# A change to a kernel

A Trainium2 kernel in raw Bass. Each change is traced through the code before it is run; then its result is given, and at the end why.

## The inputs

From the reference program:

~~~python
D_MODEL = 1024
BATCH = 1
SEQ = 512
DEPTH = 1
CHUNK = 64
N_PREV_CHUNKS = 8
BAND_CHUNKS = N_PREV_CHUNKS + 1
N_HEADS = 16
HEAD_DIM = 64
D_ATTN = N_HEADS * HEAD_DIM
D_CONV = D_MODEL
CONV_WIDTH = 3
MAX_REL = 256
D_FF = 4 * D_MODEL
N_BRANCHES = 2
EPS = 1e-6
NEG_INF = -1e30
DEPTH_2 = 2
F32 = jnp.float32
N_MIXERS = 4
GRID_W = 64
MEM_LEN = 256
NORM_EPS = 1e-6
ATT_HEADS = 16
ATT_KV_HEADS = 4
ATT_HEAD_DIM = D_MODEL // ATT_HEADS
ATT_Q_W = ATT_HEADS * ATT_HEAD_DIM
ATT_KV_W = ATT_KV_HEADS * ATT_HEAD_DIM
ROPE_THETA = 10000.0
WINDOW = 128
ATT_BLOCK = 128
NA_ROWS_MAX = 8
NA_COLS = 16
NA_QCOLS = 16
NA_KCOLS = NA_QCOLS + NA_COLS
X_HEADS = 4
X_HEAD_DIM = 128
X_W = X_HEADS * X_HEAD_DIM
HG_KEY_DIM = 128
HG_HEADS = D_MODEL // HG_KEY_DIM
HG_VAL_DIM = D_MODEL // HG_HEADS
HG_W = HG_HEADS * HG_KEY_DIM
HG_CHUNK = 16
SSM_INNER = 2 * D_MODEL
SSM_HEAD_DIM = 64
SSM_HEADS = SSM_INNER // SSM_HEAD_DIM
SSM_GROUPS = 8
SSM_HEADS_PER_GROUP = SSM_HEADS // SSM_GROUPS
def setup_inputs(seed=0):
    out = dict(first_inputs(seed))
    for name, value in second_inputs(seed + 1).items():
        if name != "x":
            out[name + "_2"] = value
    return out
def setup_inputs(seed=0):
    import zlib
    import numpy as np
    out = dict(_drawn_inputs(seed))
    spreads = {}
    factors = {'q_norm_g': 8.0,
     'k_norm_g': 8.0,
     'conv_b': 4.901,
     'b_gate': 8.0,
     'mem_norm_g_2': 4.602,
     'a_sink_2': 8.0,
     'b_lb_logits_2': 60.632,
     'ffn_conv_b_2': 4.283,
     'b_norm_g_2': 8.0}
    for name, (base, spread) in spreads.items():
        noise = np.random.default_rng([zlib.crc32(name.encode()), seed]).standard_normal(out[name].shape)
        drawn = base * np.exp(spread * noise) if base else spread * noise
        out[name] = jnp.asarray(drawn.astype(out[name].dtype))
    for name, factor in factors.items():
        out[name] = (out[name] * factor).astype(out[name].dtype)
    return out
~~~

## The kernel

This version passes the check below. Parts that the changes do not touch are left out, as marked.

~~~python
import itertools
from contextlib import ExitStack
import numpy as np
import concourse.bass as bass
from concourse import mybir
F32 = mybir.dt.float32
F32R = mybir.dt.float32r
ALU = mybir.AluOpType
ACT = mybir.ActivationFunctionType
P = 128
T = 512
D = 1024
DT = D // P
BLOCKS = T // P
EPS = 1e-6
NEG = -1e30
# ... lines 17 to 19 left out
BANKS = 4
HEADS, HEAD_DIM, CHUNK, MAX_REL = 16, 64, 64, 256
# ... lines 22 to 24 left out
P_BUFS = 2 * (LOOK + 1)
# ... lines 26 to 28 left out
X_HEADS = 4
FF2 = 2816 // P
HG_HEADS, HG_CHUNK = 8, 16
CHUNKS = T // HG_CHUNK
BLOCK_CHUNKS = P // HG_CHUNK
TOKENS = ["q0", "q1", "k0", "k1", "v0", "v1"]
WIDE = {"ffn_in0": (4, 5, 6), "ffn_in1": (4, 5, 6), "b_in": (6, 5), "b_out": (4,)}
# ... lines 36 to 59 left out
CONST_W = _at
MASK_COLS = {}
_at = 0
for _name, _n in [(f"{d}{level}", P if level == 0 else P // 2) for d in "fb" for level in range(4)]:
# ... lines 64 to 69 stand in the diff
        self.first_slot, self.first_cb, self.prev = first_slot, first_cb, prev
        self.slots = cbs * kt // SLOT_TILES
        self.lead = name in LEAD
        self.free = None
# ... lines 74 to 79 left out
def place_accumulators(stages, names):
    last, turn = {}, 0
    for name in names:
        st = stages[name]
        st.banks, st.before = [], []
        for c in range(st.cbs):
            extra = BANKS <= c < BANKS + len(WIDE.get(name, ()))
            bank = WIDE[name][c - BANKS] if extra else turn % BANKS
# ... lines 88 to 92 left out
class Order:
    def __init__(self, eng, own):
        self.eng, self.own, self.count, self.last = eng, own, {}, None
    def wait(self):
        if self.last is not None:
            self.eng.wait_ge(*self.last)
    def __call__(self, ins, sem=None):
        sem = self.own if sem is None else sem
# ... lines 101 to 106 left out
class Joined:
    def __init__(self, first, tiles, second):
        self.first, self.tiles, self.second = first, tiles, second
    def __getitem__(self, index):
        _, k, cols = index
        return self.first[:, k, cols] if k < self.tiles else self.second[:, k - self.tiles, cols]
class Unit:
    def __init__(self, q, k, width, bias, scale, sink, v, out_part, out_cols, last, dst, heads_bias=None):
        self.q, self.k, self.width, self.bias, self.scale, self.sink = q, k, width, bias, scale, sink
        self.v, self.out_part, self.out_cols, self.last, self.dst = v, out_part, out_cols, last, dst
        self.heads_bias = heads_bias
def build(nc, stream, x_in, mem_in, consts_in, rope_in, params_in, masks_in, ext_in, out):
# ... lines 119 to 128 left out
    with ExitStack() as ctx:
        def sem(name):
            return ctx.enter_context(nc.semaphore(name))
        KB = 1024
        base = (nc.sbuf_base + 63) // 64 * 64
        def sb(name, shape, offset, dtype=F32):
            return nc.alloc_sbuf_tensor_at(name, [P] + list(shape), dtype, offset=base + offset)
        w_raw = sb("w_raw", [RING, D], 0)
        w_lo = sb("w_lo", [RING, SLOT_TILES, P], 0, F32R)
        w_hi = sb("w_hi", [RING, SLOT_TILES, P], 24 * KB, F32R)
        x_res = sb("x_res", [DT, T], 48 * KB)
        h_hi = sb("h_hi", [DT, T], 64 * KB, F32R)
# ... lines 141 to 148 stand in the diff
        for name, n in [("zero", 1), ("k_g8", 1), ("half_gate_b", 16), ("lower", 16), ("one_less", 16), ("less_one", 16), ("eps_d", 1), ("eps_q", 1),
                        ("eps_v", 1), ("neg_sink", 16), ("neg_max", P_BUFS), ("row_sum", P_BUFS), ("sink_exp", P_BUFS), ("inv_sum", P_BUFS),
                        ("rms_tok", BLOCKS), ("rstd_tok", BLOCKS), ("eps_tok", BLOCKS),
                        ("head_sums", 16), ("head_root", 16), ("head_inv", 16), ("decay_f", CHUNKS), ("decay_b", CHUNKS),
                        ("block_f", BLOCKS), ("block_b", BLOCKS),
                        ("lb_exp", 32), ("root_warm", 1)]:
            small[name] = sb(name, [n], at)
            at += -(-4 * n // 32) * 32
        at = (at + 63) // 64 * 64
        rope = sb("rope", [2, T], at)
        ffn_tmp = sb("ffn_tmp", [2, T], at)
        at += 4 * KB
# ... lines 161 to 164 left out
        def ar(name, shape, kb, dtype=F32):
            return sb(name, shape, arena + int(kb * KB), dtype)
# ... lines 167 to 189 left out
        up_hi, up_lo = Joined(x0_hi, 1, h_hi[:, 1:, :]), Joined(x0_lo, 1, h_lo[:, 1:, :])
        mem = ar("mem", [DT, MEM], 80)
        mem_k = [ar(f"mem_k{i}", [X_HEADS, MEM], 80 + 8 * i) for i in range(2)]
        mem_v = [ar(f"mem_v{i}", [MEM // P, X_HEADS * P], 84 + 8 * i) for i in range(2)]
# ... lines 194 to 200 stand in the diff
        xq = ar("xq", [X_HEADS, T], 48)
        probs2 = ar("probs2", [P_BUFS, T], 56)
        probs2_t = ar("probs2_t", [2, T], 68)
        y_all = sb("y_all", [DT, T], 64 * KB)
        hid_hi = ar("hid_hi", [FF2, T], 0, F32R)
        hid_lo = ar("hid_lo", [FF2, T], 44, F32R)
        hid_tmp = ar("hid_tmp", [FF2, T], 44)
# ... lines 208 to 221 stand in the diff
        end_f, end_b = ar("end_f", [3 * CHUNKS + 2], 93.5), ar("end_b", [3 * CHUNKS + 2], 95.5)
        def const(name, n=P):
            c = CONST_COLS[name]
# ... lines 225 to 229 left out
        ps_s = [ctx.enter_context(nc.psum_tensor(f"ps_s{i}", [P, T], F32)) for i in range(2)]
        ps_t = ctx.enter_context(nc.psum_tensor("ps_t", [P, T], F32))
        ps_o = ctx.enter_context(nc.psum_tensor("ps_o", [P, T], F32))
# ... lines 233 to 312 left out
        hg_k = [sem(f"hg_k{d}") for d in range(2)]
        hg_st = sem("hg_st")
        hg_ket = sem("hg_ket")
        hg_s = sem("hg_s")
        hg_ke = sem("hg_ke")
        hg_u = sem("hg_u")
        hg_chain = sem("hg_chain")
# ... lines 320 to 342 left out
        for layer in range(2):
            for h in range(X_HEADS):
                for t in range(BLOCKS):
                    units_x[layer].append(Unit(
# ... lines 347 to 349 left out
                        dst=o2[:, h + (0 if layer else DT), :]))
# ... lines 351 to 377 left out
        def _(sp):
            sp.dma_start(w_raw[:, 0, :], stream[0]).then_inc(loaded[0], 16)
            for i, part in enumerate(map(slice, X_CUTS[:-1], X_CUTS[1:])):
                sp.dma_start(x_res[:, part, :], x_in[:, part, :]).then_inc(x_loaded[i], 16)
# ... lines 382 to 385 left out
            sp.dma_start(masks_f32[:], masks_in).then_inc(masks_loaded, 16)
# ... lines 387 to 396 left out
        def _(pool):
            def split(slot):
# ... lines 399 to 405 left out
                else:
                    hi_done, first = hi_made, 2 * (slot - len(ACT_SLOTS) * (slot > ACT_SLOTS[0]))
                    for half in (slice(0, D // 2), slice(D // 2, D)):
                        nc.gpsimd.tensor_copy(hi[:, half], raw[:, half]).then_inc(hi_made, 1)
# ... lines 410 to 425 left out
        def _(pe):
# ... lines 427 to 437 left out
            def three_passes(st, ps, s, t, x_hi, x_lo, k, cols, done=1):
# ... lines 439 to 441 left out
                mm = nc.tensor.matmul(ps, lo, x_hi[:, k, 0:cols], start=False, stop=(k == st.kt - 1))
                if t == SLOT_TILES - 1 and done:
                    mm.then_inc(slot_done, done)
# ... lines 445 to 534 left out
            def transpose_v(st, c, src, blocks=BLOCKS):
# ... lines 536 to 538 left out
                for b in range(blocks):
                    mm = nc.tensor.transpose(ps_t[:, b * P:(b + 1) * P], src[:, b * P:(b + 1) * P], const("ident"))
                mm.then_inc(vt_done, 1)
            def scores(units, j):
# ... lines 543 to 548 left out
                for b in range(blocks):
                    cols = slice(b * P, (b + 1) * P)
                    for i, u in enumerate(pair):
                        mm = nc.tensor.matmul(ps_s[i][:, cols], u.q, u.k[:, cols], start=True, stop=True)
                        if b == blocks - 1:
                            mm.then_inc(s_ready, 1)
            def attention(units, p, p_t, also, begun=0):
                u0 = n["unit"]
                def turn(i):
# ... lines 558 to 560 left out
                    src = p[:, (u0 + i) % P_BUFS, :]
                    for b in range(u.width // P):
                        mm = nc.tensor.transpose(ps_t[:, b * P:(b + 1) * P], src[:, b * P:(b + 1) * P], const("ident"))
                    mm.then_inc(pt_made, 1)
                def weigh(j):
# ... lines 566 to 572 left out
                    for b, i in order if rows < P else sorted(order, key=lambda at: at[1]):
                        u = pair[i]
                        mm = nc.tensor.matmul(ps_o[u.out_part:u.out_part + rows, u.out_cols[0]:u.out_cols[1]], u.v[b],
                                              p_t[:, (u0 + 2 * j + i) % 2, b * P:(b + 1) * P],
                                              start=(b == 0), stop=(b == blocks - 1))
                        if b == blocks - 1:
                            mm.then_inc(pv_done, 1)
# ... lines 580 to 595 left out
            def tokens(g, x_hi, x_lo, ready, then):
                st = stages[TOKENS[g]]
                for s in range(st.slots):
                    slot = st.first_slot + s
                    pe.wait_ge(split_made, slot + 1)
                    for b in range(BLOCKS):
# ... lines 602 to 604 left out
                        for half in range(2):
# ... lines 606 to 613 left out
                            mm = nc.tensor.matmul(out_, x_hi[:, k, cols], lo, start=False, stop=(k == st.kt - 1))
                        if b == BLOCKS - 1:
                            mm.then_inc(slot_done, 1)
                        elif s == st.slots - 1:
                            mm.then_inc(tok_made, 1)
                        then(s * BLOCKS + b)
            def first_sums(at):
# ... lines 621 to 624 left out
                if at == 13:
                    take_t(rms_tok_made, 1)
                    pe.wait_ge(rms_ready, 1)
                    for b in range(BLOCKS):
                        mm = nc.tensor.transpose(ps_t[:, b * P:(b + 1) * P], rms[:, b * P:(b + 1) * P], const("ident"))
                    mm.then_inc(rms_turned, 1)
            def turn_tokens(g, at):
                if at in (2, 4, 6, 8):
# ... lines 633 to 636 left out
                    for c in range(BANKS):
                        cols = slice(c * P, (c + 1) * P)
                        mm = nc.tensor.transpose(ps_t[:, cols], qk_tok[:, i % 2, cols], const("ident"))
                    mm.then_inc(qk_turned, 1)
# ... lines 641 to 661 left out
            for half in range(2):
                looped(stages[f"up{half}"], 4, up_hi, up_lo, ready=waits_for(h_ready, n["h"]), then=early_norm)
                looped(stages[f"down{half}"], 4, u_hi, u_lo, ready=waits_for(u_ready, half * HALF))
            n["h"] += DT
            def square_sums(src, last):
                for b in range(BLOCKS):
                    mm = nc.tensor.matmul(ps_t[:, b:b + 1], src[:, b * P:(b + 1) * P], const("ones")[:, 0:1],
# ... lines 669 to 674 left out
            def last_block(st, x_hi, x_lo, sq, then):
# ... lines 676 to 692 left out
                for b in range(BLOCKS):
                    mm = nc.tensor.matmul(ps_o[:, b * P:(b + 1) * P], rstd[:, b:b + 1].to_broadcast([P, P]), const("ident"),
                                          start=True, stop=True)
                mm.then_inc(y_rstd, 1)
# ... lines 697 to 774 left out
            def out_lead(k, done=1):
                pe.wait_ge(o_ready, DT + 12 + k + 1)
                lead_step(stages["b_out"], k, o_hi3, o_lo2, done=done)
            first = X_HEADS * DT
            block_at(st, X_HEADS, h_hi, h_lo)
            summed_norm()
            block_at(st, X_HEADS + 1, h_hi, h_lo)
            block_tiles(st, first + 2 * DT, first + B_IN_CUT[0], h_hi, h_lo)
            pe.wait_ge(st.free, X_HEADS + 2)
            attention(units_x[1], probs2, probs2_t, {
# ... lines 785 to 826 stand in the diff
                    mm = nc.tensor.transpose(ps_t[:, b * P:(b + 1) * P], hg_block_k[d][:, b * P:(b + 1) * P], const("ident"))
                mm.then_inc(hg_ket, 1)
# ... lines 829 to 835 stand in the diff
                    mm = nc.tensor.matmul(bank[:, b * P:(b + 1) * P], [hg_ke_f, hg_ke_b][d][:, src, :], hg_v[:, src, :],
                                          start=True, stop=True)
                mm.then_inc(hg_u, 1)
# ... lines 839 to 842 left out
                n["sq"] += 1
            def head_out(h):
                pe.wait_ge(hg_chain, h + 1)
# ... lines 846 to 852 stand in the diff
                        parts.append((hg_state_b[:, b, :], hg_qb_b[:, cols]))
                    for i, (left, right) in enumerate(parts):
                        mm = nc.tensor.matmul(ps_o[:, cols], left, right, start=(i == 0), stop=(i == len(parts) - 1))
                mm.then_inc(hg_o, 1)
                n["o"] += 1
            v0 = n["v"]
# ... lines 859 to 864 stand in the diff
                    head_out(h - 1)
                transpose_v(st, X_HEADS + 5 * h + 1, hg_in[h % 2][:, 1, :])
                if h == HG_HEADS - 1:
                    head_sum(h - 1)
                head_in(h + 1, 2)
                if 0 < h < HG_HEADS - 1:
# ... lines 871 to 878 left out
                    head_in(1, 4)
                head_scores(h, 1)
                head_keys(h, 1)
# ... lines 882 to 891 stand in the diff
            head_sum(HG_HEADS - 1)
            block_tiles(st, lead_tiles + 4, lead_tiles + early, o_hi3, o_lo2, done=0)
            out_lead(11, done=1 + early // SLOT_TILES)
            block_tiles(st, lead_tiles + early, lead_tiles + st.kt, o_hi3, o_lo2)
            mixer_out(st, o_hi3, stages["ffn_in1"], BANKS + 1)
            conv_mlp(1)
        @block.scalar
        def _(act):
            n = {"sq": 0, "y": 0, "rms": 0, "unit": 0, "rstd": 0, "x": 0, "next": 0}
            def squared(src, cols=T, sq=square):
# ... lines 902 to 904 left out
                nc.scalar.activation(sq[:, n["sq"] % bufs, 0:cols], src, ACT.Square).then_inc(sq_ready, 1)
                n["sq"] += 1
            def post_norm(st, sq=square):
                for i in range(DT):
# ... lines 909 to 912 left out
                    if i < DT - 1:
                        act.wait_ge(st.free, i + 1)
                        src = y_all[:, i, :]
                    else:
                        nc.scalar.activation(small["root_warm"][:], small["eps_d"][:], ACT.Sqrt)
                        act.wait_ge(slot_done, st.made(i))
                        src = banks[st.banks[i]][:]
                    nc.scalar.activation(sq[:, i % 2, :] if i else ps_t[:], src, ACT.Square).then_inc(y_sq, 1)
                n["y"] += 1
                root(n["y"], 1.0 / D, small["eps_d"][:], BLOCKS, summed=y_sum)
            def root(sums, scale, eps, cols=T, dst=rms, summed=sq_used):
# ... lines 924 to 926 left out
                nc.scalar.activation(dst[:, 0:cols], ps_t[:, 0:cols], ACT.Sqrt, scale=scale, bias=eps).then_inc(rms_ready, 1)
                n["rms"] += 1
            def x_half(i, gain, dst=None):
                nc.scalar.activation(h_hi[:, i, :] if dst is None else dst, x_res[:, i, :], ACT.Copy, scale=gain(i)).then_inc(x_hi_made, 1)
            def x_square(i, dst=None):
                if dst is None:
                    if i >= 2:
                        act.wait_ge(x_sq_used, (DT - 1) * (n["x"] // DT) + i - 1)
                    dst = square[:, i % 2, :]
                nc.scalar.activation(dst, x_res[:, i, :], ACT.Square).then_inc(x_sq, 1)
# ... lines 937 to 939 left out
            def attention(units, p, p_t, also, between=None):
# ... lines 941 to 974 left out
                def out_of(j):
                    if units[2 * j + 1].last:
                        act.wait_ge(pv_done, u0 + 2 * j + 2)
                        nc.scalar.activation(units[2 * j + 1].dst, ps_o[:], ACT.Copy).then_inc(o_copied, 1)
# ... lines 979 to 991 left out
            for part, (first, end) in enumerate(zip(X_CUTS[:-1], X_CUTS[1:])):
                act.wait_ge(x_loaded[part], 16)
# ... lines 994 to 1046 left out
            for i in range(2 * HALF):
                t_ = u_tmp[:, i % 2, :]
                act.wait_ge(stages[f"up{i // HALF}"].free, i % HALF + 1)
                nc.scalar.activation(t_, t_, ACT.Square).then_inc(u_squared, 1)
# ... lines 1051 to 1053 left out
                nc.scalar.activation(u_hi[:, i % HALF, :], t_, ACT.Copy).then_inc(u_hi_made, 1)
# ... lines 1055 to 1057 left out
            def gelus(layer):
                for i in range(FF2):
                    act.wait_ge(conv_ready, layer * FF2 + i + 1)
                    t_ = ffn_tmp[:, i % 2, :]
                    nc.scalar.activation(t_, t_, ACT.Gelu_apprx_tanh).then_inc(gelu_ready, 1)
                    act.wait_ge(hid_made, layer * FF2 + i + 1)
                    nc.scalar.activation(hid_hi[:, i, :], t_, ACT.Copy).then_inc(hid_hi_made, 1)
# ... lines 1065 to 1084 left out
            for i in range(10):
                src = q_win[:, i, :] if i < DT else k_win[:, i - DT, :]
# ... lines 1087 to 1119 left out
            def head_act(h, j, func, done):
                if 0 <= h < HG_HEADS:
                    act.wait_ge(st.free, X_HEADS + 5 * h + j + 1)
                    t_ = hg_in[h % 2][:, j, :]
                    nc.scalar.activation(t_, t_, func).then_inc(done, 1)
# ... lines 1125 to 1140 left out
            def head_keys(h, d):
# ... lines 1142 to 1144 left out
                nc.scalar.activation([hg_ke_f, hg_ke_b][d][:].rearrange("p b n -> p (b n)"), ps_t[:], ACT.Copy).then_inc(hg_ke, 1)
            def head_forget(h):
                if h == HG_HEADS:
                    return
                for d, key in enumerate([hg_key_f, hg_key_b]):
                    i = 8 * d + h
                    act.wait_ge(hg_sig, 2 * h + d + 1)
                    if h:
                        act.wait_ge(hg_k[d], h)
                    nc.scalar.activation(key[:], hg_in[h % 2][:, 2 + d, :], ACT.Identity, scale=small["less_one"][:, i:i + 1],
                                         bias=small["one_less"][:, i:i + 1]).then_inc(hg_key[d], 1)
            def head_rest(h, d):
                act.wait_ge(hg_rest, 2 * h + d + 1)
                end, near, rest = (end_f, end_b)[d][:, 1:CHUNKS + 1], (near_f, near_b)[d][:], hg_in[h % 2][:, 2 + d, :]
                nc.scalar.activation(small["decay_" + "fb"[d]][:], end, ACT.Exp)
                nc.scalar.activation(near, near, ACT.Exp)
                nc.scalar.activation(rest, rest, ACT.Exp).then_inc(hg_rest_exp, 1)
            def round_slot(h, at):
                slot = ACT_SLOTS[0] + 5 * h + at
                if slot in ACT_SLOTS:
# ... lines 1165 to 1167 left out
                    for half in (slice(0, D // 2), slice(D // 2, D)):
                        nc.scalar.activation(hi[:, half], w_raw[:, s, half], ACT.Copy).then_inc(act_hi, 1)
# ... lines 1170 to 1172 left out
            for h in range(HG_HEADS):
# ... lines 1174 to 1180 left out
                for d, (qd, grow) in enumerate([(hg_qd_f, hg_grow_f), (hg_qd_b, hg_grow_b)]):
                    act.wait_ge(hg_cum, 2 * h + d + 1)
                    b_ = hg_in[h % 2][:, 2 + d, :]
                    nc.scalar.activation(qd[:], b_, ACT.Exp).then_inc(hg_exp, 1)
                    nc.scalar.activation(grow[:], b_, ACT.Exp, scale=-1.0).then_inc(hg_exp, 1)
# ... lines 1186 to 1193 left out
                nc.scalar.activation(hg_v[:].rearrange("p b n -> p (b n)"), ps_t[:], ACT.Copy).then_inc(v_ready, 1)
# ... lines 1195 to 1211 left out
        def _(dve):
            step = Order(dve, dve_own)
            n = {"y": 0, "rms": 0, "v": 0, "unit": 0, "sink": 0, "o": 0, "x": 0, "x_hi": DT}
            def split(src, hi, lo, sem_, gain=None):
                step.wait()
                if gain is None:
                    step(nc.vector.tensor_copy(hi, src))
                    step.wait()
                    step(nc.vector.tensor_tensor(lo, src, f32(hi), ALU.subtract), sem_)
                else:
                    step(nc.vector.tensor_scalar(hi, src, gain, None, ALU.mult))
                    step.wait()
                    step(nc.vector.scalar_tensor_tensor(lo, src, gain, f32(hi), ALU.mult, ALU.subtract), sem_)
# ... lines 1225 to 1238 left out
            def x_sum(i):
# ... lines 1240 to 1242 left out
                done = x_sq_used if i < DT - 1 else x_total
# ... lines 1244 to 1254 left out
            def add_norm(gain, next_gain=None, summed=True):
# ... lines 1256 to 1265 left out
                def rest(i):
# ... lines 1267 to 1291 left out
            def scaled(st, c, dst, factor=None):
# ... lines 1293 to 1295 left out
                src, by = banks[st.banks[c]][:, 0:cols], rstd_in[:, 0:cols]
# ... lines 1297 to 1310 left out
            def attention(units, p, also):
# ... lines 1312 to 1324 left out
                def scales(j):
# ... lines 1326 to 1337 left out
                    for i in range(2):
                        part = p[:, b + i, 0:units[2 * j + i].width]
# ... lines 1340 to 1361 left out
            for part, (first, end) in enumerate(zip(X_CUTS[:-1], X_CUTS[1:])):
                dve.wait_ge(x_loaded[part], 16)
                for i in range(first, end):
                    dve.wait_ge(x_hi_made, i + 1)
                    step.wait()
                    step(nc.vector.scalar_tensor_tensor(h_lo[:, i, :], x_res[:, i, :], param("norm1_g", i), f32(h_hi[:, i, :]),
                                                        ALU.mult, ALU.subtract), h_ready)
            step.wait()
            step(nc.vector.tensor_scalar(small["k_g8"][:], param("k_g"), float(HEAD_DIM) ** 0.5, None, ALU.mult))
# ... lines 1371 to 1374 left out
            step(nc.vector.scalar_tensor_tensor(small["eps_tok"][:], small["rms_tok"][:], float(HEAD_DIM) * EPS, small["rms_tok"][:],
                                                ALU.mult, ALU.mult))
            step.wait()
            step(nc.vector.reciprocal(small["rstd_tok"][:], small["rms_tok"][:]), rms_tok_made)
            lb = lambda d, l: params[:, PARAM_COLS["lb_logits"] + 16 * d + 8 * l:PARAM_COLS["lb_logits"] + 16 * d + 8 * l + 8]
# ... lines 1380 to 1387 stand in the diff
                step.wait()
                c = PARAM_COLS["b_gate"]
                step(nc.vector.tensor_scalar(small["half_gate_b"][:], params[:, c:c + 16], 0.5, None, ALU.mult))
# ... lines 1391 to 1397 left out
            def tok_sums(i):
                cols = slice(8 * (i % 2), 8 * (i % 2) + 8)
# ... lines 1400 to 1442 left out
            def conv(c):
                i, part = divmod(c, 3)
                t_, u = ffn_tmp[:, 0, :], ffn_tmp[:, 1, :]
# ... lines 1446 to 1518 left out
            def conv_mlp(layer, next_gain, summed=True):
                invert_rms(rstd_in)
                st = stages[f"ffn_in{layer}"]
                def conv(i):
                    g, t_ = hid_tmp[:, i, :], ffn_tmp[:, i % 2, :]
# ... lines 1524 to 1532 left out
                def hidden(i):
                    up, t_ = hid_tmp[:, i, :], ffn_tmp[:, i % 2, :]
# ... lines 1535 to 1553 left out
            def split_out(i, o_hi, taken=None):
                if taken is not None:
                    dve.wait_ge(o_copied, taken)
                split(o2[:, i, :], o_hi[:, i, 0:T], o_lo2[:, i, :], o_ready)
# ... lines 1558 to 1560 left out
            for c in range(XQ_FIRST):
# ... lines 1562 to 1568 left out
                for i in plan.get(c, []):
                    dst, turned = q_win[:, i, :] if i < DT else k_win[:, i - DT, :], normed[:, i % 2, :]
# ... lines 1571 to 1620 left out
            for j in range(X_HEADS - 1):
                also[X_FIRST + max(DT, BLOCKS * (j + 1) + 1)].append(lambda j=j: split_out(DT + j, o_hi2, first_o + DT + j + 1))
            attention(units_win + units_x[0], probs2, also)
            split_out(DT + X_HEADS - 1, o_hi2, n["o"])
# ... lines 1625 to 1628 left out
            for j in range(X_HEADS):
                scaled(st, j, xq[:, j, :])
            def head_in(h, j):
                if h < HG_HEADS:
                    scaled(st, X_HEADS + 5 * h + j, hg_in[h % 2][:, j, :])
# ... lines 1634 to 1642 stand in the diff
            dve.wait_ge(pv_done, n["unit"])
            by_chunk = lambda ap: ap.rearrange("p (c t) -> p c t", t=HG_CHUNK)
            key, qd, grow, qb = (hg_key_f, hg_key_b), (hg_qd_f, hg_qd_b), (hg_grow_f, hg_grow_b), (hg_qb_f, hg_qb_b)
            small_of = lambda name, d: small[name + "_" + "fb"[d]]
            for t_ in [end_f, end_b]:
                step.wait()
                step(nc.vector.memset(t_[:], 0.0))
            def near_of(d, side, level):
                return (near_f, near_b)[d][:, (3 * side + level) * CHUNKS:(3 * side + level + 1) * CHUNKS]
            def head_states(h):
                for d, state in enumerate([hg_state_f, hg_state_b]):
                    dve.wait_ge(hg_u, 2 * h + d + 1)
                    blk = small_of("block", d)
# ... lines 1656 to 1669 stand in the diff
                    way = slice(None) if d == 0 else slice(None, None, -1)
                    dve.wait_ge(hg_ln, 2 * h + d + 1)
                    step.wait()
                    step(nc.vector.tensor_tensor_scan(b_[:, way], const("reset", T), b_[:, way], 0.0, ALU.mult, ALU.add),
                         hg_cum)
            def head_decays(h, d):
                b_, end, near = hg_in[h % 2][:, 2 + d, :], (end_f, end_b)[d], (near_f, near_b)[d]
                step.wait()
                step(nc.vector.tensor_copy(
                    end[:, 1:3 * CHUNKS + 1].rearrange("p (l c) -> p l c", c=CHUNKS),
                    by_chunk(b_)[:, :, 0 if d else HG_CHUNK - 1].unsqueeze(1).to_broadcast([P, 3, CHUNKS])))
# ... lines 1681 to 1693 left out
            def head_queries(h, d):
# ... lines 1695 to 1697 left out
                step(nc.vector.tensor_tensor(qd[d][:], qd[d][:], hg_in[h % 2][:, 0, :], ALU.mult))
                step.wait()
                step(nc.vector.tensor_tensor(grow[d][:], grow[d][:], key[d][:], ALU.mult))
            def decayed(dst, src, d, side, level, half, done=None):
                by = near_of(d, side, level)
                if half is None:
                    src, dst, by = by_chunk(src), by_chunk(dst), by.unsqueeze(2).to_broadcast([P, CHUNKS, HG_CHUNK])
                else:
# ... lines 1706 to 1712 stand in the diff
                step(nc.vector.tensor_tensor(dst, src, by, ALU.mult), done)
            def head_levels(h, d):
                rest = hg_in[h % 2][:, 2 + d, :]
# ... lines 1716 to 1724 stand in the diff
                    dve.wait_ge(hg_o, h)
                for d in range(2):
                    decayed(qb[d][:], qd[d][:], d, 0, 2, None)
                    before, decay, blk = near_of(d, 0, 2), small_of("decay", d), small_of("block", d)
                    at_ = slice(0 if d else BLOCK_CHUNKS - 1, None, BLOCK_CHUNKS)
# ... lines 1730 to 1765 stand in the diff
                step(nc.vector.scalar_tensor_tensor(o2[:, X_HEADS + h, :], ps_o[:], param("b_norm_g", h), ffn_tmp[:, 1, :], ALU.mult, ALU.mult),
                     o_taken)
                dve.wait_ge(hg_silu_g, h + 1)
                step.wait()
                step(nc.vector.tensor_tensor(o2[:, X_HEADS + h, :], o2[:, X_HEADS + h, :], hg_in[h % 2][:, 4, :], ALU.mult), hg_normed)
            x_o = n["o"]
            for s_ in (hg_s_f, hg_s_b):
                step.wait()
                step(nc.vector.memset(s_[:], 0.0))
            for h in range(HG_HEADS):
# ... lines 1776 to 1787 left out
                head_in(h + 1, 2)
                head_blocks(h)
                if h:
# ... lines 1791 to 1805 stand in the diff
            mixer_out(1)
            conv_mlp(1, None)
def weight_tiles(w):
# ... lines 1809 to 1812 left out
def span_mask(i, half, d):
    queries = i[i // half % 2 == (1 if d == "f" else 0)]
    keys_in = i // half % 2 == (0 if d == "f" else 1)
    return keys_in[:, None] & (i[:, None] // half // 2 == queries[None, :] // half // 2)
def shape_constants():
# ... lines 1818 to 1820 left out
    half = HEAD_DIM // 2
# ... lines 1822 to 1826 left out
    mask = lambda keep: np.where(keep, 0.0, NEG)
    parts = {
# ... lines 1829 to 1834 left out
    keep = {"f0": (q // HG_CHUNK == k // HG_CHUNK) & (q <= k), "b0": (q // HG_CHUNK == k // HG_CHUNK) & (q >= k),
            **{f"{d}{level}": span_mask(i, HG_CHUNK << (level - 1), d) for d in "fb" for level in range(1, 4)}}
    masks = np.concatenate([keep[c] for c in MASK_COLS], 1).astype(np.float32)
# ... lines 1838 to 1841 left out
def layout(a):
# ... lines 1843 to 1850 left out
    cols = np.concatenate([np.arange(h * HEAD_DIM, (h + 1) * HEAD_DIM) for h in perm])
# ... lines 1852 to 1864 left out
    at = 0
# ... lines 1866 to 1879 left out
    consts, rope, masks = shape_constants()
# ... lines 1881 to 1892 left out
~~~

## The check

Each version is built for the chip and then run in the instruction-level simulator with its race detector on. The run must end, and the outputs must be finite and agree with the reference within bounds. A version can fail by a data race, a semaphore race, a deadlock, NaN or inf, wrong values, a read of memory that it has not written, or a refusal by the build. The simulator fills memory that was never written with NaN and refuses most reads of bytes that still belong to an earlier tile.

## Change 1, to the kernel above

~~~diff
--- before.py
+++ after.py
@@ -64,6 +64,7 @@
     MASK_COLS[_name] = _at
     _at += _n
 MASK_W = _at
+KEEP_COLS = {name: P * i for i, name in enumerate(["f0", "b0", "1", "2", "3"])}
 class Stage:
     def __init__(self, name, cbs, kt, first_slot, first_cb, prev):
         self.name, self.cbs, self.kt = name, cbs, kt
@@ -141,8 +142,8 @@
         h_lo = sb("h_lo", [DT, T], 80 * KB, F32R)
         consts = sb("consts", [CONST_W], 96 * KB)
         at = 96 * KB + -(-4 * CONST_W // 32) * 32
-        masks = sb("masks", [MASK_W], at, mybir.dt.uint8)
-        at += -(-MASK_W // 32) * 32
+        masks = sb("masks", [P * len(KEEP_COLS)], at, mybir.dt.uint8)
+        at += -(-P * len(KEEP_COLS) // 32) * 32
         params = sb("params", [PARAM_W], at)
         at += -(-4 * PARAM_W // 32) * 32
         small = {}
@@ -194,7 +195,8 @@
         o2 = ar("o2", [12, T], 0)
         o_lo2 = ar("o_lo2", [12, T], 0, F32R)
         o_hi2 = ar("o_hi2", [12, T], 24, F32R)
-        o_hi3 = Joined(ar("o_hi_x", [X_HEADS, T], 24, F32R), X_HEADS, sb("o_hi_heads", [HG_HEADS, T], 80 * KB, F32R))
+        o_hi3 = Joined(ar("o_hi_x", [X_HEADS - 1, T], 84, F32R), X_HEADS - 1,
+                       Joined(ar("o_hi_x3", [1, T], 24, F32R), 1, sb("o_hi_heads", [HG_HEADS, T], 80 * KB, F32R)))
         q_win = ar("q_win", [DT, T], 24)
         k_win = ar("k_win", [2, T], 40)
         v_win = ar("v_win", [BLOCKS, KV_HEADS * HEAD_DIM], 44)
@@ -208,14 +210,14 @@
         masks_f32 = ar("masks_f32", [MASK_W], 92)
         hg_in = [ar(f"hg_in{i}", [5, T], 24 + 10 * i) for i in range(2)]
         hg_v = ar("hg_v", [BLOCKS, P], 44)
-        (hg_key_f, hg_key_b, hg_qd_f, hg_qd_b, hg_grow_f, hg_grow_b, hg_qb_f, hg_qb_b) = [
+        (hg_key_f, hg_key_b, hg_qd_b, hg_qd_f, hg_grow_f, hg_grow_b, hg_qb_f, hg_qb_b) = [
             ar(n, [T], 46 + 2 * i) for i, n in enumerate(
-                ["hg_key_f", "hg_key_b", "hg_qd_f", "hg_qd_b", "hg_grow_f", "hg_grow_b", "hg_qb_f", "hg_qb_b"])]
+                ["hg_key_f", "hg_key_b", "hg_qd_b", "hg_qd_f", "hg_grow_f", "hg_grow_b", "hg_qb_f", "hg_qb_b"])]
         hg_s_f, hg_s_b, hg_ke_f, hg_ke_b = [ar(n, [BLOCKS, P], 62 + 2 * i) for i, n in enumerate(
             ["hg_s_f", "hg_s_b", "hg_ke_f", "hg_ke_b"])]
-        hg_level_q = [ar(f"hg_level_q{d}", [2, T // 2], 70 + 2 * d) for d in range(2)]
-        hg_level_k = [ar(f"hg_level_k{d}", [2, T], 74 + 4 * d) for d in range(2)]
-        hg_block_k = [ar(f"hg_block_k{d}", [T], 82 + 2 * d) for d in range(2)]
+        hg_level_q, hg_level_k = ar("hg_level_q", [2, T], 70), ar("hg_level_k", [3, T], 74)
+        hg_block_k = [ar(f"hg_block_k{d}", [T], 80 + 2 * d) for d in range(2)]
+        hg_qd_both = ar("hg_qd_both", [2, T + HG_CHUNK], 50)
         hg_state_f = ar("hg_state_f", [BLOCKS - 1, P], 90)
         hg_state_b = ar("hg_state_b", [BLOCKS - 1, P], 92)
         near_f, near_b = ar("near_f", [6 * CHUNKS], 94), ar("near_b", [6 * CHUNKS], 94.75)
@@ -785,42 +787,38 @@
                 i - LOOK: [lambda a=a, end=end: block_tiles(st, first + a, first + end, h_hi, h_lo)]
                 for i, (a, end) in enumerate(zip(B_IN_CUT[:-1], B_IN_CUT[1:]))})
             def head_scores(h, part):
-                pe.wait_ge(hg_k[min(part, 1)], h + 1)
-                qd, key, rest = (hg_qd_f, hg_qd_b), (hg_grow_f, hg_grow_b), hg_in[h % 2][:, 2:4, :]
-                def own(d, bank, at):
-                    for b in range(BLOCKS):
-                        mm = nc.tensor.matmul(bank[:, at + b * P:at + (b + 1) * P], key[d][:, b * P:(b + 1) * P],
-                                              qd[d][:, b * P:(b + 1) * P], start=True, stop=True)
-                    return mm
-                def level(d, i, bank, at):
-                    half = HG_CHUNK << i
+                qd, grow = (hg_qd_f, hg_qd_b), (hg_grow_f, hg_grow_b)
+                def own(d, bank):
                     for b in range(BLOCKS):
                         cols = slice(b * P, (b + 1) * P)
-                        if i == 0:
-                            k_ = rest[:, d, cols]
-                            q_ = qd[d][:, cols].rearrange("p (s x t) -> p s x t", x=2, t=half)[:, :, 1 - d, :]
+                        mm = nc.tensor.matmul(bank[:, cols], grow[d][:, cols], qd[d][:, cols], start=True, stop=True)
+                    mm.then_inc(hg_st, 1)
+                def level(i, bank):
+                    for b in range(BLOCKS):
+                        cols = slice(b * P, (b + 1) * P)
+                        if i:
+                            q_ = hg_level_q[:, i - 1, cols]
                         else:
-                            k_, q_ = hg_level_k[d][:, i - 1, cols], hg_level_q[d][:, i - 1, b * P // 2:(b + 1) * P // 2]
-                        mm = nc.tensor.matmul(bank[:, at + b * P // 2:at + (b + 1) * P // 2], k_, q_, start=True, stop=True)
-                    return mm
+                            q_ = hg_qd_both[:, :, cols].rearrange("p x (s u) -> p s x u", u=2 * HG_CHUNK)[:, :, :, 0:HG_CHUNK]
+                        mm = nc.tensor.matmul(bank[:, cols], hg_level_k[:, i, cols], q_, start=True, stop=True)
+                    mm.then_inc(hg_st, 1)
                 if part == 0:
+                    pe.wait_ge(hg_k[0], h + 1)
                     if h:
                         pe.wait_ge(hg_chain, h)
                     else:
                         pe.wait_ge(s_used, n["unit"])
-                    own(0, ps_s[0], 0)
-                    level(0, 0, ps_s[1], 0)
-                    mm = level(0, 1, ps_s[1], T // 2)
+                    own(0, ps_s[0])
+                elif part == 1:
+                    pe.wait_ge(hg_k[1], h + 1)
+                    level(0, ps_s[1])
+                    pe.wait_ge(hg_s, 5 * h + 1)
+                    level(1, ps_s[0])
                 else:
-                    pe.wait_ge(hg_s, 3 * h + part)
-                    if part == 1:
-                        level(0, 2, ps_s[0], 0)
-                        level(1, 2, ps_s[0], T // 2)
-                        level(1, 0, ps_s[1], 0)
-                        mm = level(1, 1, ps_s[1], T // 2)
-                    else:
-                        mm = own(1, ps_s[0], 0)
-                mm.then_inc(hg_st, 1)
+                    pe.wait_ge(hg_s, 5 * h + 2)
+                    level(2, ps_s[1])
+                    pe.wait_ge(hg_s, 5 * h + 3)
+                    own(1, ps_s[0])
             def head_keys(h, d):
                 take_t(hg_ke, 2 * h + d + 1)
                 for b in range(BLOCKS):
@@ -829,7 +827,7 @@
             def head_updates(h, d):
                 bank = ps_s[1 - d]
                 pe.wait_ge(v_ready, v0 + h + 1)
-                pe.wait_ge(hg_s, 3 * h + 2 + d)
+                pe.wait_ge(hg_s, 5 * h + 4 + d)
                 pe.wait_ge(hg_ke, 2 * h + d + 1)
                 for b in range(BLOCKS - 1):
                     src = b + d
@@ -846,7 +844,7 @@
                 out_free()
                 for b in range(BLOCKS):
                     cols = slice(b * P, (b + 1) * P)
-                    parts = [(hg_v[:, b, :], hg_s_f[:, b, :]), (hg_v[:, b, :], hg_s_b[:, b, :])]
+                    parts = [(hg_v[:, b, :], hg_ke_f[:, b, :])]
                     if b:
                         parts.append((hg_state_f[:, b - 1, :], hg_qb_f[:, cols]))
                     if b < BLOCKS - 1:
@@ -859,6 +857,7 @@
             for h in range(HG_HEADS):
                 head_in(h + 1, 0)
                 if h:
+                    head_updates(h - 1, 0)
                     head_updates(h - 1, 1)
                 head_in(h + 1, 1)
                 if h:
@@ -882,10 +881,10 @@
                 if h:
                     head_in(h + 1, 4)
                 head_scores(h, 2)
-                head_updates(h, 0)
-            head_updates(HG_HEADS - 1, 1)
             st = stages["b_out"]
             lead_tiles, early = BANKS * st.kt, st.kt - 1
+            head_updates(HG_HEADS - 1, 0)
+            head_updates(HG_HEADS - 1, 1)
             out_lead(10)
             head_out(HG_HEADS - 1)
             block_tiles(st, lead_tiles, lead_tiles + 4, o_hi3, o_lo2)
@@ -1380,8 +1379,16 @@
             ex = lambda d, l: small["lb_exp"][:, 16 * d + 8 * l:16 * d + 8 * l + 8]
             def later_constants():
                 dve.wait_ge(masks_loaded, 16)
-                step.wait()
-                step(nc.vector.tensor_copy(masks[:], masks_f32[:]))
+                for d, name in enumerate("fb"):
+                    c, m = KEEP_COLS[name + "0"], MASK_COLS[name + "0"]
+                    step.wait()
+                    step(nc.vector.tensor_copy(masks[:, c:c + P], masks_f32[:, m:m + P]))
+                    for level in range(1, 4):
+                        half = HG_CHUNK << (level - 1)
+                        c, m = KEEP_COLS[str(level)], MASK_COLS[name + str(level)]
+                        step.wait()
+                        step(nc.vector.tensor_copy(masks[:, c:c + P].rearrange("p (s x t) -> p s x t", x=2, t=half)[:, :, 1 - d, :],
+                                                   masks_f32[:, m:m + P // 2].rearrange("p (s t) -> p s t", t=half)))
                 step.wait()
                 c = PARAM_COLS["sink"]
                 step(nc.vector.tensor_scalar(small["neg_sink"][:], params[:, c:c + HEADS], -1.0, None, ALU.mult))
@@ -1634,9 +1641,6 @@
                 else:
                     for i in [(4, 5), (), (6, 7), (8, 9), (10,)][j]:
                         split_out(i, o_hi3)
-            for t_ in hg_level_k:
-                step.wait()
-                step(nc.vector.memset(t_[:], 0.0))
             head_in(0, 0)
             head_in(0, 1)
             attention(units_x[1], probs2, {min(b_in_turn(j), len(units_x[1]) - 1): [lambda j=j: head_in(0, j)] for j in range(2, 5)})
@@ -1656,14 +1660,15 @@
                     u_ = ps_s[1 - d][:, 0:(BLOCKS - 1) * P].rearrange("p (b n) -> p b n", n=P)
                     for i in range(BLOCKS - 1):
                         b = BLOCKS - 2 - i if d else i
-                        done = hg_chain if d and i == BLOCKS - 2 else None
                         step.wait()
                         if i == 0:
-                            step(nc.vector.tensor_copy(state[:, b, :], u_[:, b, :]), done)
+                            step(nc.vector.tensor_copy(state[:, b, :], u_[:, b, :]))
                         else:
                             over = b + d
                             step(nc.vector.scalar_tensor_tensor(state[:, b, :], state[:, b + 2 * d - 1, :], blk[:, over:over + 1],
-                                                                u_[:, b, :], ALU.mult, ALU.add), done)
+                                                                u_[:, b, :], ALU.mult, ALU.add))
+                step.wait()
+                step(nc.vector.tensor_tensor(hg_ke_f[:], hg_s_f[:], hg_s_b[:], ALU.add), hg_chain)
             def head_sums(h):
                 for d in range(2):
                     b_ = hg_in[h % 2][:, 2 + d, :]
@@ -1706,7 +1711,7 @@
                     m = 2 << level
                     pick = lambda ap: ap.rearrange("p (s x c t) -> p s x c t", x=2, c=m, t=HG_CHUNK)[:, :, half]
                     src = pick(src)
-                    dst = pick(dst) if side else dst.rearrange("p (s c t) -> p s c t", c=m, t=HG_CHUNK)
+                    dst = pick(dst)
                     by = by.rearrange("p (s x c) -> p s x c", x=2, c=m)[:, :, half].unsqueeze(3).to_broadcast(
                         [P, CHUNKS // m // 2, m, HG_CHUNK])
                 step.wait()
@@ -1716,9 +1721,12 @@
                 dve.wait_ge(hg_rest_exp, 2 * h + d + 1)
                 step.wait()
                 step(nc.vector.tensor_tensor(rest, rest, key[d][:], ALU.mult))
+                own_half = lambda ap: ap.rearrange("p (s x t) -> p s x t", x=2, t=HG_CHUNK)[:, :, d, :]
+                step.wait()
+                step(nc.vector.tensor_copy(own_half(hg_level_k[:, 0, :]), own_half(rest)))
                 for level in range(2):
-                    decayed(hg_level_q[d][:, level, :], qd[d][:], d, 0, level, 1 - d)
-                    decayed(hg_level_k[d][:, level, :], rest, d, 1, level, d)
+                    decayed(hg_level_q[:, level, :], qd[d][:], d, 0, level, 1 - d)
+                    decayed(hg_level_k[:, level + 1, :], rest, d, 1, level, d)
                 decayed(hg_block_k[d][:], rest, d, 1, 2, None, hg_k[d])
             def head_blocks(h):
                 if h:
@@ -1730,36 +1738,20 @@
                     step.wait()
                     step(nc.vector.tensor_tensor(blk[:], before[:, at_], decay[:, at_], ALU.mult))
             def head_scores(h, part):
-                dve.wait_ge(hg_st, 3 * h + part + 1)
-                into = [hg_s_f, hg_s_b]
-                def keep(d, level, bank, at, done=None):
-                    m = MASK_COLS["fb"[d] + str(level)]
-                    mask = masks[:, m:m + (P if level == 0 else P // 2)]
-                    if level == 0:
-                        dst = into[d][:]
-                        dims = [P, BLOCKS, P]
-                        src = bank[:, at:at + T].rearrange("p (b n) -> p b n", n=P)
-                        mask = mask.unsqueeze(1).to_broadcast(dims)
-                    else:
-                        half = HG_CHUNK << (level - 1)
-                        spans = P // half // 2
-                        dst = into[d][:].rearrange("p b (s x t) -> p b s x t", x=2, t=half)[:, :, :, 1 - d, :]
-                        src = bank[:, at:at + T // 2].rearrange("p (b s t) -> p b s t", b=BLOCKS, t=half)
-                        mask = mask.rearrange("p (s t) -> p s t", t=half).unsqueeze(1).to_broadcast(
-                            [P, BLOCKS, spans, half])
-                    step.wait()
-                    step(nc.vector.copy_predicated(dst, mask, src), done)
+                def keep(name, into, bank):
+                    nth = ["f0", "1", "2", "3", "b0"].index(name)
+                    mask = masks[:, KEEP_COLS[name]:KEEP_COLS[name] + P].unsqueeze(1).to_broadcast([P, BLOCKS, P])
+                    dve.wait_ge(hg_st, 5 * h + nth + 1)
+                    step.wait()
+                    step(nc.vector.copy_predicated(into[:], mask, bank[:].rearrange("p (b n) -> p b n", n=P)), hg_s)
                 if part == 0:
-                    keep(0, 0, ps_s[0], 0)
-                    keep(0, 1, ps_s[1], 0)
-                    keep(0, 2, ps_s[1], T // 2, hg_s)
+                    keep("f0", hg_s_f, ps_s[0])
                 elif part == 1:
-                    keep(0, 3, ps_s[0], 0)
-                    keep(1, 3, ps_s[0], T // 2)
-                    keep(1, 1, ps_s[1], 0)
-                    keep(1, 2, ps_s[1], T // 2, hg_s)
+                    keep("1", hg_s_f, ps_s[1])
+                    keep("2", hg_s_f, ps_s[0])
                 else:
-                    keep(1, 0, ps_s[0], 0, hg_s)
+                    keep("3", hg_s_f, ps_s[1])
+                    keep("b0", hg_s_b, ps_s[0])
             def head_out(h):
                 dve.wait_ge(hg_rstd, h + 1)
                 step.wait()
@@ -1791,15 +1783,10 @@
                     head_out(h - 1)
                 head_in(h + 1, 3)
                 head_scores(h, 1)
-                if h == HG_HEADS - 2:
-                    split_out(0, o_hi3, x_o)
                 head_in(h + 1, 4)
-                if h == HG_HEADS - 2:
-                    split_out(1, o_hi3, x_o)
                 head_scores(h, 2)
-                if h == HG_HEADS - 2:
-                    split_out(2, o_hi3, x_o)
-                    split_out(3, o_hi3, x_o)
+                if 1 <= h < X_HEADS or h == HG_HEADS - 2:
+                    split_out(min(h, X_HEADS) - 1, o_hi3, x_o)
             head_states(HG_HEADS - 1)
             head_out(HG_HEADS - 1)
             split_out(X_HEADS + HG_HEADS - 1, o_hi3)
~~~

### Trace

1. The diff in order.
 - `KEEP_COLS` is added with five 128-wide mask names, and `masks` is resized to hold them.
 - `o_hi3` becomes a nested `Joined`: tiles 0 to 2 at arena 84 KB, tile 3 at 24 KB, and the heads at absolute 80 KB.
 - `hg_qd_b` and `hg_qd_f` swap places. `hg_level_q` and `hg_level_k` are shared between directions, `hg_block_k` moves to 80 KB, and `hg_qd_both` aliases 50 KB.
 - PE `head_scores` goes to five products per head, with `hg_st` and `hg_s` counted 5h. `head_updates` gets new waits and places. `head_out` reads `hg_ke_f`.
 - DVE gets new mask copies, no memset of `hg_level_k`, a sum into `hg_ke_f` that posts `hg_chain`, a copy into level-k row 0, new `keep` calls, and moved `split_out` calls.

2. Masks. `MASK_W` is 2·(128+3·64) = 640, and the new width is 5·128 = 640. `-(-P * len(KEEP_COLS) // 32) * 32` gives 640 too, so later offsets do not move. For level 1, d=0 fills x=1 and d=1 fills x=0 from 64 source columns, with s=4 and t=16. Level 3 has s=1 and t=64. Each row of `masks` is fully written before use, after `masks_loaded`.

3. Memory map in arena KB.
 - key_f 46, key_b 48, qd_b 50, qd_f 52, grow_f 54, grow_b 56, qb 58 to 62.
 - s_f 62, s_b 64, ke_f 66, ke_b 68, level_q 70 to 74, level_k 74 to 80, block_k 80 to 84.
 - o_hi_x 84 to 90, state_f 90 to 91.5, state_b 92 to 93.5, end_f at 93.5, near at 94.
 None of the live ones overlap. `mem_k[1]` (88 to 92) belongs to `units_x[1]`, and the DVE passes `dve.wait_ge(pv_done, n["unit"])` before the head loop, so the splits at h=1 and later follow those reads. Lines 161 to 164 and 167 to 189 are left out, so another buffer at 84 to 90 cannot be excluded from print. The printed heads area names none.

4. Does `hg_qd_both` address the right bytes? Its row is 528 floats = 2112 bytes. Row 0 starts at 50 KB, which is qd_b token 0. Row 1 starts at 52 KB + 64 bytes, which is qd_f token 16. With `u=32` cut to 16, x=0 gives qd_b tokens 32s to 32s+15, and x=1 gives qd_f tokens 32s+16 to 32s+31. The last read is row 1 element 495, qd_f token 511, so grow_f at 54 KB is not touched. Output columns in order s, x, u match tokens 32s to 32s+31. Every later dim steps inside the partition, as the Trainium skill's SBUF page requires, and there are three free dims.

5. Are the merged level products right? Level-k row 0 gets `own_half(rest)` with x=d: f keys in first halves, b keys in second halves. A second-half query is an f query and keeps only first-half keys through mask "1". Rows 1 and 2 are written by `decayed` with m=2 and m=4, keys at x=d and queries at x=1-d. Those are spans of 32 and 64 tokens, agreeing with masks "2" and "3". PE pairs `hg_level_q[:, i - 1]` with `hg_level_k[:, i]`, and DVE writes level and level+1. The pairing holds.

6. The removed memset. Old level-k rows got zeros in the unwritten half. Now d=0 and d=1 together write all 512 columns of each row before `hg_k[1]` is posted, and PE reads them only after `pe.wait_ge(hg_k[1], h + 1)`. No unwritten byte is read.

7. Semaphores for h=0.
 - own(0) to ps_s[0], hg_st 1. level 0 to ps_s[1], hg_st 2.
 - Wait hg_s 1 (f0 taken), level 1 to ps_s[0], hg_st 3.
 - Wait hg_s 2, level 2 to ps_s[1], hg_st 4. Wait hg_s 3, own(1) to ps_s[0], hg_st 5.
 - `head_updates(0,0)` uses ps_s[1] after hg_s 4, and `head_updates(0,1)` uses ps_s[0] after hg_s 5.
 DVE takes f0, 1, 2, 3, b0 with waits 1 to 5. For h=3 the same runs at 16 to 20, and for h=7 at 36 to 40. At h≥1 the first product waits `hg_chain >= h`, posted after both update banks were read. Each bank changes hands only after its reader.

8. Is there a cycle? Updates for h-1 are issued at the start of iteration h and need hg_s 5(h-1)+5, which DVE posts at the end of iteration h-1. hg_u counts d=0 then d=1, as `head_states` waits. The old d=1 update stood in the same place. The last pair comes after the loop, before `out_lead(10)`. DVE `head_states(h - 1)` lies in left-out lines, but it already waited on that d=1 update. No loop of waits appears.

9. Reuse of `hg_ke_f`. ACT writes the keys, PE reads them in `head_updates(h,0)`, and DVE waits `hg_u` 2h+1 and 2h+2 before the sum, so the overwrite is ordered. PE `head_out(h)` waits `hg_chain` h+1, now on the sum itself. The next ACT write is `head_keys(h+1, 0)`, which needs the PE transpose that posts `hg_ket`. In iteration h+1 `head_out(h)` stands before `transpose_v`. The printed key work for that head follows, and the d=0 call falls in left-out lines that come after. The TensorE page states matmuls complete in program order, so the read is over. `hg_s_f` and `hg_s_b` are now read only by DVE, with `step.wait()` between.

10. Values of the sum. f0 and b0 fill chunk diagonals, and masks 1 to 3 fill all other chunk pairs once. Unwritten triangle entries stay zero from the memset of both. Adding the two and multiplying by `hg_v` equals the old two products. The discarded products use exponentials of decays no larger than one in level operands, so nothing new grows.

11. WAR on shared level buffers. DVE writes head h+1 only after `keep("b0")` waited hg_st 5h+5, the last PE read of qd, grow and levels. ACT exponentials for h+1 wait `hg_cum`, posted by DVE scans; their exact place is in left-out lines, and the final wait there covers the same reads as the old 3h+3.

12. `split_out`: h=1,2,3 give tiles 0,1,2, and h=6 gives min(6,4)-1 = 3. `o_ready` therefore still rises in tile order, before tile 4 at h=7. Tile 3 lands on `hg_in[0][:, 0]`, the queries of head 6, dead after `head_queries(6, d)`; head 8 never loads. `o_copied` is waited at `x_o`. Nested `Joined` resolves tile 3 to o_hi_x3[0] and tile 4 to heads[0].

13. Weighing: no fault is met. The riskiest new access is the DVE sum into `hg_ke_f`, closed by the `hg_u` waits before it and by `hg_ket` after `head_out`. The remaining doubt is the left-out memory map at 84 to 90 KB. The forecast is a pass.

Verdict before the run: it passes the check (chance of passing: 84 in 100).

### Result

The version read memory that it had not written, or went out of bounds.

~~~text
RuntimeError: Attempt to read data for sbuf tensor hg_qd_both_152 (id: 109) accessed memory that's potentially conflicting with
  - hg_qd_b_138 (line 136, 
~~~

## Trying a fix

The message refuses a read through `hg_qd_both_152` (id 109) of bytes that may conflict with `hg_qd_b_138`; `line 136` belongs to the latter entry, and the rest is cut. Change 1 allocates `hg_qd_both` at 50 KB, over the separate tensors `hg_qd_b` (50) and `hg_qd_f` (52). ACT's `activation(qd[:], ...)` and DVE's `tensor_tensor(qd[d][:], ...)` write through those two names; PE's `level(0, ps_s[1])` reads through `hg_qd_both`, which nothing writes. The addresses agree, the owner does not. The repair can give both directions and the paired read one tensor. Making the two names slices of `hg_qd_both` leaves every use as it stands. Its row is 528 floats, so flat columns 512 to 1023 are `hg_qd_f`. No other printed alias of the change is read without writes under its own name.

~~~diff
--- before.py
+++ after.py
@@ -211,7 +211,7 @@
         hg_in = [ar(f"hg_in{i}", [5, T], 24 + 10 * i) for i in range(2)]
         hg_v = ar("hg_v", [BLOCKS, P], 44)
-        (hg_key_f, hg_key_b, hg_qd_b, hg_qd_f, hg_grow_f, hg_grow_b, hg_qb_f, hg_qb_b) = [
-            ar(n, [T], 46 + 2 * i) for i, n in enumerate(
-                ["hg_key_f", "hg_key_b", "hg_qd_b", "hg_qd_f", "hg_grow_f", "hg_grow_b", "hg_qb_f", "hg_qb_b"])]
+        hg_key_f, hg_key_b = ar("hg_key_f", [T], 46), ar("hg_key_b", [T], 48)
+        hg_grow_f, hg_grow_b, hg_qb_f, hg_qb_b = [
+            ar(n, [T], 54 + 2 * i) for i, n in enumerate(["hg_grow_f", "hg_grow_b", "hg_qb_f", "hg_qb_b"])]
         hg_s_f, hg_s_b, hg_ke_f, hg_ke_b = [ar(n, [BLOCKS, P], 62 + 2 * i) for i, n in enumerate(
             ["hg_s_f", "hg_s_b", "hg_ke_f", "hg_ke_b"])]
@@ -219,4 +219,6 @@
         hg_block_k = [ar(f"hg_block_k{d}", [T], 80 + 2 * d) for d in range(2)]
         hg_qd_both = ar("hg_qd_both", [2, T + HG_CHUNK], 50)
+        hg_qd_flat = hg_qd_both[:].rearrange("p x n -> p (x n)")
+        hg_qd_b, hg_qd_f = hg_qd_flat[:, 0:T], hg_qd_flat[:, T:2 * T]
         hg_state_f = ar("hg_state_f", [BLOCKS - 1, P], 90)
         hg_state_b = ar("hg_state_b", [BLOCKS - 1, P], 92)
~~~

Writes and reads of both directions now go through `hg_qd_both`, at the same bytes as before, so the refused read has one owner. The declared extent still runs 32 floats into `hg_grow_f`, but no access goes past flat element 1023. That is harmless if ownership follows accessed bytes, as the shared `hid_lo` and `hid_tmp` suggest. Slicing an access pattern again is the smaller risk. A later race around the merged buffers could still have been hidden. Chance of passing: 80 in 100.

The patched version passed the check.

The run confirms that a single owner for both directions passes, and that the race detector accepts the declared overhang over `hg_grow_f`; it was not run on a chip. The patch only quiets the check: addresses, instructions and waits stay as they were, and no part of the change is given up; only the separate allocations of `hg_qd_b` and `hg_qd_f` under `hg_qd_both` are gone. "Which nothing writes" holds for the printed lines; some ACT and DVE lines are left out.

## Why change 1 failed

The rule comes from the stated check: most reads of bytes that still belong to an earlier tile are refused, even where the address is the intended one. Before the change, the level product took its queries from `qd[d][:, cols]`, the name its writers used. A chip has no tensor names, and `pe.wait_ge(hg_k[1], h + 1)` follows both directions' DVE work, so by the code this read does no harm there; not run on a chip.

The trace in hindsight. Step 4 stopped too early. It asked "Does `hg_qd_both` address the right bytes?", got the arithmetic right, and closed there. It never asked under which name the bytes were written. The printed `qd = (hg_qd_f, hg_qd_b)` beside a separate `ar("hg_qd_both", ..., 50)` raised that question before the run.

Step 3 is false as a map. Its list leaves out `hg_qd_both`, then says "None of the live ones overlap". That tensor spans 2 · 528 · 4 = 4224 bytes from 50 KB, covering both qd tensors and the first 128 bytes of `hg_grow_f`. The patched version keeps that overhang and passes, so the 128 bytes were not the fault.

Step 6's "No unwritten byte is read" concerns `hg_level_k` and does not settle the read through `hg_qd_both`. Step 13's "no fault is met" is false for this check. It placed the remaining doubt at 84 to 90 KB and called the `hg_ke_f` sum the riskiest access, passing over the new read through `hg_qd_both`. The patched version keeps the same level products and counts.

To carry over. When a change adds a second allocation over live tensors to get a combined access pattern, check that the bytes are written under the name that the new read uses, as well as that the addresses match. In this simulator, views sliced from one allocation pass where most reads through a separate overlapping allocation, whose bytes were written under other names, are refused.
